# A change to a kernel

A Trainium2 kernel in raw Bass. Each change is traced through the code before it is run; then its result is given, and at the end why.

## The inputs

From the reference program:

~~~python
D_MODEL = 1024
BATCH = 1
SEQ = 512
DEPTH = 2
N_A_LAYERS = DEPTH // 2
N_B_LAYERS = DEPTH - N_A_LAYERS
S5_GROUP = 16
S5_GROUPS = D_MODEL // S5_GROUP
S5_STATE = 64
DT_MIN = 1e-3
DT_MAX = 1e-1
LAMBDA_RE_MAX = -1e-4
HEAD_DIM = 64
N_Q_HEADS = D_MODEL // HEAD_DIM
N_KV_HEADS = 4
Q_PER_KV = N_Q_HEADS // N_KV_HEADS
WINDOW = 128
BLOCK = 128
D_FF = 4 * D_MODEL
NORM_EPS = 1e-5
kernel_name = "yoco_s5_swa_sink_hybrid"
_drawn_inputs = setup_inputs
def setup_inputs(seed: int = 0) -> dict:
    key = jax.random.key(seed)
    ks = jax.random.split(key, 26)
    f32 = jnp.float32
    nrm = lambda k, shape, s: jax.random.normal(k, shape, f32) * s
    G, P, GC, D = S5_GROUPS, S5_STATE, S5_GROUP, D_MODEL
    HQ = N_Q_HEADS * HEAD_DIM
    HKV = N_KV_HEADS * HEAD_DIM
    x = jax.random.normal(ks[0], (BATCH, SEQ, D), f32)
    norm_mix = 1.0 + nrm(ks[1], (DEPTH, D), 0.02)
    norm_mlp = 1.0 + nrm(ks[2], (DEPTH, D), 0.02)
    norm_kv = 1.0 + nrm(ks[3], (D,), 0.02)
    norm_final = 1.0 + nrm(ks[4], (D,), 0.02)
    s5_a_re = -0.5 + nrm(ks[5], (N_A_LAYERS, G, P), 0.01)
    s5_a_im = (jnp.pi * jnp.arange(P, dtype=f32))[None, None, :] + nrm(ks[6], (N_A_LAYERS, G, P), 0.01)
    s5_log_dt = jax.random.uniform(ks[7], (N_A_LAYERS, G), f32, math.log(DT_MIN), math.log(DT_MAX))
    s5_b_re = nrm(ks[8], (N_A_LAYERS, G, P, GC), (2.0 * GC) ** -0.5)
    s5_b_im = nrm(ks[9], (N_A_LAYERS, G, P, GC), (2.0 * GC) ** -0.5)
    s5_c_re = nrm(ks[10], (N_A_LAYERS, G, GC, P), P ** -0.5)
    s5_c_im = nrm(ks[11], (N_A_LAYERS, G, GC, P), P ** -0.5)
    s5_d = nrm(ks[12], (N_A_LAYERS, D), 1.0)
    s5_w_glu = nrm(ks[13], (N_A_LAYERS, D, 2 * D), D ** -0.5)
    s5_b_glu = nrm(ks[14], (N_A_LAYERS, 2 * D), 0.01)
    w_kv = nrm(ks[15], (D, 2 * HKV), D ** -0.5)
    b_kv = nrm(ks[16], (2 * HKV,), 0.01)
    w_q = nrm(ks[17], (N_B_LAYERS, D, HQ), D ** -0.5)
    b_q = nrm(ks[18], (N_B_LAYERS, HQ), 0.01)
    sinks = nrm(ks[19], (N_B_LAYERS, N_Q_HEADS), 0.5)
    w_o = nrm(ks[20], (N_B_LAYERS, HQ, D), HQ ** -0.5)
    b_o = nrm(ks[21], (N_B_LAYERS, D), 0.01)
    w_mlp_in = nrm(ks[22], (DEPTH, D, D_FF), D ** -0.5)
    w_mlp_out = nrm(ks[23], (DEPTH, D_FF, D), D_FF ** -0.5)
    return {"x": x, "norm_mix": norm_mix, "norm_mlp": norm_mlp, "norm_kv": norm_kv,
            "norm_final": norm_final, "s5_a_re": s5_a_re, "s5_a_im": s5_a_im,
            "s5_log_dt": s5_log_dt, "s5_b_re": s5_b_re, "s5_b_im": s5_b_im,
            "s5_c_re": s5_c_re, "s5_c_im": s5_c_im, "s5_d": s5_d, "s5_w_glu": s5_w_glu,
            "s5_b_glu": s5_b_glu, "w_kv": w_kv, "b_kv": b_kv, "w_q": w_q, "b_q": b_q,
            "sinks": sinks, "w_o": w_o, "b_o": b_o, "w_mlp_in": w_mlp_in,
            "w_mlp_out": w_mlp_out}
def setup_inputs(seed=0):
    import zlib
    import numpy as np
    out = dict(_drawn_inputs(seed))
    spreads = {}
    factors = {'norm_mix': 6.371,
     'norm_kv': 8.0,
     'norm_final': 8.074,
     's5_a_re': 64.0,
     's5_b_glu': 8.0,
     'b_kv': 46.775,
     'b_q': 8.0,
     'sinks': 64.0,
     'b_o': 46.278}
    for name, (base, spread) in spreads.items():
        noise = np.random.default_rng([zlib.crc32(name.encode()), seed]).standard_normal(out[name].shape)
        drawn = base * np.exp(spread * noise) if base else spread * noise
        out[name] = __import__('jax').numpy.asarray(drawn.astype(out[name].dtype))
    for name, factor in factors.items():
        out[name] = (out[name] * factor).astype(out[name].dtype)
    return out
~~~

## The kernel

This version passes the check below. Parts that the changes do not touch are left out, as marked.

~~~python
from contextlib import ExitStack
import numpy as np
import concourse.bass as bass
from concourse import mybir
F32 = mybir.dt.float32
F32R = mybir.dt.float32r
ALU = mybir.AluOpType
ACT = mybir.ActivationFunctionType
AX = mybir.AxisListType
P = 128
D = 1024
L = 512
KT = D // P
FF = 4 * D
NB_FF = FF // D
EPS = 1e-5
J = 8
NK = L // J
C = 16
G = D // C
S = 64
GP = G // 2
OCT = 8
NO = G // OCT
OGP = OCT // 2
HD = 64
NQ = 16
NKV = 4
BLK = 128
NBLK = L // BLK
QUADS = 4
LAM_MAX = -1e-4
U_GLU = 0
U_MLP = (U_GLU + 2 * KT, U_GLU + 2 * KT + 2 * NB_FF * KT + 4 + 2 * KT)
U_KV = U_MLP[0] + 2 * NB_FF * KT
U_Q = U_KV + 4
U_O = U_Q + KT
NU = U_MLP[1] + 2 * NB_FF * KT
assert U_O + KT == U_MLP[1] and U_GLU == 0
PRM = {}
# ... lines 41 to 43 left out
    PRM[_name] = (_at, _at + _n)
    _at += _n
N_PRM = _at
N_LAM = PRM["log_dt"][1]
NPOW = (J + 1) + J
CST = {}
_at = 0
for _name, _n in (("pow", NPOW), ("chunk", NK), ("keep", NK), ("same_step", P), ("ident", P), ("ones", P)):
    CST[_name] = (_at, _at + _n)
    _at += _n
N_CST = _at
COL = {}
_at = 0
for _name, _n in (("b_val", KT), ("b_gate", KT), ("g_mlp0", KT), ("g_kv", KT), ("g_q", KT), ("g_mlp1", KT),
                  ("g_out", KT), ("b_k", 2), ("b_q", KT), ("b_o", KT), ("b_v", NKV * HD), ("sink", NQ)):
    COL[_name] = (_at, _at + _n)
    _at += _n
N_COL = _at
H_MLP = (KT, KT + NB_FF * KT + KT)
H_O = KT + NB_FF * KT
SETUP_EXP, SETUP_PH, SETUP_POW, SETUP_MS = 4, 10, 25, 46
STAT_A = (1, 3, 4, 5)
TWO_PI = 6.283185
PI_ = 3.1415925
ROUND = 1.5 * 2.0 ** 23
def build(nc, panels, xu_d, x_d, prm_d, ddiag_d, cst_d, mask_d, col_d, out_d):
    ctx = ExitStack()
    with ctx:
        y_dram = nc.dram_tensor("y_scratch", (G, C, J, NK), F32, kind="Internal").ap()
        def sb(name, shape, dt=F32, where=ctx):
            return where.enter_context(nc.sbuf_tensor(name, shape, dt))
        def sem(name):
            return ctx.enter_context(nc.semaphore(name))
        h = sb("h", [P, KT, L])
        raw = sb("raw", [P, 2, D])
        early = ExitStack()
        w_tmp = sb("w_tmp", [P, 4, OGP, J + 1, C], where=early)
        early.close()
        w_hi = sb("w_hi", [P, 4, D], F32R)
        w_lo = sb("w_lo", [P, 4, D], F32R)
        cst = sb("cst", [P, N_CST])
        col = sb("col", [P, N_COL])
        acc = sb("acc", [P, L])
        rstd = sb("rstd", [P, L])
        rcol = sb("rcol", [P, NBLK])
        stat = sb("stat", [P, L])
        scol = sb("scol", [P, NBLK])
        gate_sb = sb("gate_sb", [P, 2])
        t1 = sb("t1", [P, L])
        t2 = sb("t2", [P, 2, L])
        s5 = ExitStack()
        prm = sb("prm", [P, N_PRM], where=s5)
        ddiag = sb("ddiag", [C, 2, GP, C], where=s5)
        small = sb("small", [P, 16, GP], where=s5)
        ph = sb("ph", [P, GP, NPOW], where=s5)
        mag = sb("mag", [P, GP, NPOW], where=s5)
        rnd = sb("rnd", [P, GP, NPOW], where=s5)
# ... lines 101 to 112 left out
        p_ri = sb("p_ri", [P, 2, 2, OGP, J, C], where=s5)
        u_sb = sb("u_sb", [P, 2, OCT, NK], where=s5)
        w_ri = sb("w_ri", [P, 2, 2, OGP, J + 1, C], where=s5)
        v_ri = sb("v_ri", [P, 2, 2, OGP, P], where=s5)
        k_out = sb("k_out", [C, 2, OGP, P], where=s5)
        toep = sb("toep", [P, 2, 2, OGP, P], where=s5)
        decay = sb("decay", [P, 2, 2, OGP, NK], where=s5)
        rc = sb("rc", [P, 2, OGP, NK], where=s5)
        rs = sb("rs", [P, 2, OGP, NK], where=s5)
        rb = sb("rb", [P, 2, OGP, NK], where=s5)
        st = sb("st", [P, 2, 2, OGP, NK + 1], where=s5)
        y_sb = sb("y_sb", [P, 2, OCT * NK], where=s5)
        xy = sb("xy", [P, G, NK], where=s5)
        s5.close()
        hid = sb("hid", [P, 2, 2, KT, L], F32R)
# ... lines 128 to 138 left out
        s_sb = sb("s_sb", [P, 2, 4, 2 * BLK], where=over)
        mask = sb("mask", [P, NBLK, 2 * BLK], where=over)
        mx = sb("mx", [P, 2, 4], where=over)
        negm = sb("negm", [P, 2, 4], where=over)
        sm = sb("sm", [P, 2, 4], where=over)
        es = sb("es", [P, 2, 4], where=over)
        den = sb("den", [P, 2, 4], where=over)
        rden = sb("rden", [P, 2, 4], where=over)
        over.close()
        ps = ctx.enter_context(nc.psum_tensor("ps", [P, 8, 512], F32))
        s_lam, s_prm, s_cst, s_h, s_col, s_mask, s_dd = (sem(n) for n in (
            "lam_in", "prm_in", "cst_in", "h_in", "col_in", "mask_in", "ddiag_in"))
        s_xu = [sem(f"xu_in{c}") for c in range(4)]
        raw_in = [sem("raw_in0"), sem("raw_in1")]
        w_hi_done, w_split = sem("w_hi_done"), sem("w_split")
        unit_done, bank_free = sem("unit_done"), sem("bank_free")
        setup_v, setup_a = sem("setup_v"), sem("setup_a")
        frame_v, frame_a = sem("frame_v"), sem("frame_a")
        sq_ready, sq_used = sem("sq_ready"), sem("sq_used")
        zeroed, passed = sem("zeroed"), sem("passed")
        p_step, p_done = sem("p_step"), sem("p_done")
        u_step, u_done, u_copied = sem("u_step"), sem("u_done"), sem("u_copied")
        w_step, w_done = sem("w_step"), sem("w_done")
        t_mm, k_mm, b_mm, y_mm = sem("t_mm"), sem("k_mm"), sem("b_mm"), sem("y_mm")
        v_evac, k_evac, k_diag = sem("v_evac"), sem("k_evac"), sem("k_diag")
        b_read, rot, st_done = sem("b_read"), sem("rot"), sem("st_done")
        t_in = [sem("toep_in0"), sem("toep_in1")]
        gelu_done = sem("gelu_done")
        y_out = [sem("y_out0"), sem("y_out1")]
        y_back = [sem("y_back0"), sem("y_back1")]
        y_hi, y_lo = sem("y_hi"), sem("y_lo")
        sig_done, glu_val = sem("sig_done"), sem("glu_val")
        h_added, sq_tmp, sq_acc = sem("h_added"), sem("sq_tmp"), sem("sq_acc")
        n_hi, n_lo = sem("n_hi"), sem("n_lo")
        stat_mm, stat_v, stat_a = sem("stat_mm"), sem("stat_v"), sem("stat_a")
        stat_col_mm, stat_c = sem("stat_col_mm"), sem("stat_c")
        hid_t, hid_sq, hid_hi, hid_lo = sem("hid_t"), sem("hid_sq"), sem("hid_hi"), sem("hid_lo")
        kv_tmp, kv_done, pads = sem("kv_tmp"), sem("kv_done"), sem("pads")
        q_tmp, q_done = sem("q_tmp"), sem("q_done")
        q_staged, s_mm, s_masked, m_step = sem("q_staged"), sem("s_mm"), sem("s_masked"), sem("m_step")
        p_exp, es_done, den_done, rden_done = sem("p_exp"), sem("es_done"), sem("den_done"), sem("rden_done")
        pt_mm, pt_v, pt_a = sem("pt_mm"), sem("pt_v"), sem("pt_a")
        o_mm, o_norm, ot_mm, ot_hi, ot_lo = sem("o_mm"), sem("o_norm"), sem("ot_mm"), sem("ot_hi"), sem("ot_lo")
        out_t, out_s = sem("out_tile"), sem("out_stored")
        def wait(eng, s, value):
            if not (isinstance(value, int) and value <= 0):
                eng.wait_ge(s, value)
        def C_(name):
            a, b = CST[name]
            return cst[:, a:b]
        def COLS(name):
            a, b = COL[name]
            return col[:, a:b]
        def PR(name):
            a, b = PRM[name]
            return prm[:, a:b]
        def octets(eng, stages, frame=None, frame_end=None, late=None):
            if frame:
                frame(0)
            if frame_end:
                frame_end(0)
            for o in range(-1, 2):
                for stage, lag in stages:
                    if 0 <= o - lag:
                        stage(o - lag, (o - lag) % 2)
                if frame and o == -1:
                    frame(1)
                if frame_end and o == -1:
                    frame_end(1)
            with eng.Fori(1, NO // 2 - 1) as i:
                if frame:
                    frame(i + 1)
                for s in range(2):
                    for stage, lag in stages:
                        stage(2 * i + (s - lag), (s - lag) % 2)
                if frame_end:
                    frame_end(i + 1)
            for o in range(NO - 2, NO + 1):
                if o == NO and late:
                    late()
                for stage, lag in stages:
                    if o - lag < NO:
                        stage(o - lag, (o - lag) % 2)
        def swapped_first(ahead, here):
            def ahead_(o, q):
                if not (isinstance(o, int) and o == 1):
                    ahead(o, q)
            def here_(o, q):
                here(o, q)
                if isinstance(o, int) and o == 0:
                    ahead(1, 1)
            return [(ahead_, -1), (here_, 0)]
        ident, ones = C_("ident"), C_("ones")
        block = ctx.enter_context(nc.Block())
        @block.sync
        def _(sp):
            sp.dma_start(prm[:, 0:N_LAM], prm_d[:, 0:N_LAM]).then_inc(s_lam, 16)
            sp.dma_start(cst[:], cst_d).then_inc(s_cst, 16)
            for c in range(4):
                part = slice(2 * c * OCT, (2 * c + 2) * OCT)
                sp.dma_start(xy[:, part, :], xu_d[:, part, :]).then_inc(s_xu[c], 16)
            sp.dma_start(prm[:, N_LAM:], prm_d[:, N_LAM:]).then_inc(s_prm, 16)
            sp.dma_start(ddiag[:], ddiag_d).then_inc(s_dd, 16)
            sp.dma_start(col[:], col_d).then_inc(s_col, 16)
            for s in range(2):
                sp.dma_start(raw[:, s, :], panels[s]).then_inc(raw_in[s], 16)
            sp.dma_start(h[:], x_d).then_inc(s_h, 16)
            def toeplitz(o, q):
                wait(sp, k_diag, o + 1)
                wait(sp, zeroed, 3)
                for j in range(J):
                    sp.dma_start(toep[j * C:(j + 1) * C, q, :, :, j * C:].rearrange("p e g n -> p (e g) n"),
                                 k_out[:, :, :, 0:(J - j) * C].rearrange("p e g n -> p (e g) n")
                                 ).then_inc(t_in[q], 16)
            def turn(o, q):
                wait(sp, gelu_done, o + 1)
                for j in range(J):
                    sp.dma_start(y_dram[bass.ds(o * OCT, OCT), :, j, :].rearrange("g c k -> c g k"),
                                 y_sb[j * C:(j + 1) * C, q, :].rearrange("c (g k) -> c g k", g=OCT)
                                 ).then_inc(y_out[q], 16)
                wait(sp, y_out[q], 16 * J * (o // 2 + 1))
                sp.dma_start(xy[:, bass.ds(o * OCT, OCT), :].rearrange("p g k -> p (g k)"),
                             y_dram[bass.ds(o * OCT, OCT)].rearrange("g c j k -> (g c) (j k)")
                             ).then_inc(y_back[q], 16)
            def next_panels():
                for u in (2, 3):
                    wait(sp, w_split, u - 1)
                    sp.dma_start(raw[:, u % 2, :], panels[u]).then_inc(raw_in[u % 2], 16)
            octets(sp, [(toeplitz, 0), (turn, 1)], late=next_panels)
            wait(sp, y_lo, KT)
            sp.dma_start(mask[:], mask_d).then_inc(s_mask, 16)
            with sp.Fori(2, NU // 2) as i:
                for s in range(2):
                    sp.wait_ge(w_split, 2 * i + s - 1)
                    sp.sem_inc(passed, 1)
                    sp.wait_ge(unit_done, 2 * i + s - 3)
                    sp.sem_inc(passed, 1)
                    sp.dma_start(raw[:, s, :], panels[2 * i + s]).then_inc(raw_in[s], 16)
            for m in range(KT):
                wait(sp, out_t, m + 1)
                sp.dma_start(out_d[m], h[:, m, :]).then_inc(out_s, 16)
            sp.wait_ge(out_s, 16 * KT)
        @block.gpsimd
        def _(pool):
            def gate():
                nc.gpsimd.tensor_tensor(gate_sb[:, 0:1], gate_sb[:, 1:2], gate_sb[:, 1:2], ALU.mult)
            nc.gpsimd.memset(gate_sb[:], 0.0).then_inc(zeroed, 1)
            wait(pool, zeroed, 1)
            nc.gpsimd.memset(st[:], 0.0).then_inc(zeroed, 1)
            nc.gpsimd.memset(toep[:], 0.0).then_inc(zeroed, 1)
            def readout(o, q):
                c_re = prm[:, bass.ds(PRM["c_re"][0] + o * OGP * C, OGP * C)].rearrange(
                    "p (g c) -> p g c", c=C).unsqueeze(2).to_broadcast([P, OGP, J + 1, C])
                c_im = prm[:, bass.ds(PRM["c_im"][0] + o * OGP * C, OGP * C)].rearrange(
                    "p (g c) -> p g c", c=C).unsqueeze(2).to_broadcast([P, OGP, J + 1, C])
                def lam(table):
                    return table[:, bass.ds(o * OGP, OGP), 0:J + 1].unsqueeze(3).to_broadcast([P, OGP, J + 1, C])
# ... lines 296 to 299 left out
                pool.wait_ge(w_step, 4 * o + 4)
                wait(pool, y_mm, o - 1)
                gate()
                nc.gpsimd.tensor_tensor(w_ri[:, q], w_tmp[:, 0:3:2], w_tmp[:, 1:4:2], ALU.add).then_inc(w_done, 1)
                r8 = mag[:, bass.ds(o * OGP, OGP), J:J + 1].to_broadcast([P, OGP, NK])
                for ri in range(2):
                    ins = nc.gpsimd.tensor_tensor(decay[:, q, ri], r8,
                                                  C_("keep").unsqueeze(1).to_broadcast([P, OGP, NK]), ALU.mult)
                ins.then_inc(w_done, 1)
# ... lines 309 to 312 left out
            readout(0, 0)
            wait(pool, sq_ready, NO)
            for o in range(NO):
                part = xy[:, o * OCT:(o + 1) * OCT, :]
                nc.gpsimd.tensor_tensor(part, part, PR("g_in")[:, o * OCT:(o + 1) * OCT].unsqueeze(2).to_broadcast(
                    [P, OCT, NK]), ALU.mult).then_inc(u_step, 1)
            readout(1, 1)
            with pool.Fori(1, NO // 2) as i:
                readout(2 * i, 0)
                readout(2 * i + 1, 1)
            wait(pool, w_done, 2 * NO)
            with pool.Fori(0, NU // 4) as i:
                for s in range(4):
# ... lines 326 to 329 left out
                    pool.wait_ge(w_hi_done, 4 * i + s + 1)
                    nc.gpsimd.tensor_tensor(w_lo[:, s, :], raw[:, s % 2, :], w_hi[:, s, :].bitcast(F32),
                                            ALU.subtract).then_inc(w_split, 1)
        @block.scalar
        def _(a):
            act_fn = nc.scalar.activation
            wait(a, s_lam, 16)
            act_fn(small[:, 0], PR("log_dt"), ACT.Exp).then_inc(setup_a, 1)
            wait(a, setup_v, SETUP_EXP)
            act_fn(small[:, 4], small[:, 3], ACT.Tanh, scale=0.5).then_inc(setup_a, 1)
            act_fn(mag[:], mag[:], ACT.Exp).then_inc(setup_a, 1)
            wait(a, setup_v, SETUP_PH)
            act_fn(l_im[:], ph[:], ACT.Sin, scale=TWO_PI).then_inc(setup_a, 1)
            act_fn(l_re[:], ph[:], ACT.Sin, scale=PI_).then_inc(setup_a, 1)
            for o in range(NO):
                wait(a, s_xu[o // 2], 16)
                wait(a, sq_used, o - 1)
                act_fn(y_sb[:, o % 2, :], xy[:, o * OCT:(o + 1) * OCT, :].rearrange("p g k -> p (g k)"),
                       ACT.Square).then_inc(sq_ready, 1)
            wait(a, setup_v, SETUP_MS)
            act_fn(rstd_u[:, 0], rstd_u[:, 1], ACT.Sqrt).then_inc(setup_a, 1)
            def frame(c):
                wait(a, frame_v, 5 * c + 3)
                pairs = bass.ds(8 * c, 8)
                act_fn(sink_[:, pairs], phk[:], ACT.Sin, scale=TWO_PI).then_inc(frame_a, 1)
                act_fn(cosk[:, pairs], phk[:], ACT.Sin, scale=PI_).then_inc(frame_a, 1)
            def copy_u(o, q):
                wait(a, u_done, o + 1)
                wait(a, b_mm, o - 1)
                act_fn(u_sb[:, q].rearrange("p g k -> p (g k)"),
                       xy[:, bass.ds(o * OCT, OCT), :].rearrange("p g k -> p (g k)"), ACT.Copy).then_inc(u_copied, 1)
            def evacuate_v(o, q):
                wait(a, t_mm, o + 1)
                act_fn(v_ri[:, q].rearrange("p r g n -> p r (g n)"), ps[:, 0:2, :], ACT.Copy).then_inc(v_evac, 1)
            def evacuate_k(o, q):
                wait(a, k_mm, o + 1)
                wait(a, t_in[1 - q], 16 * J * ((o + 1) // 2))
                act_fn(k_out[:].rearrange("p e g n -> p e (g n)"), ps[0:C, 2:4, :], ACT.Copy).then_inc(k_evac, 1)
            def gelu(o, q):
                wait(a, y_mm, o + 1)
                wait(a, y_out[1 - q], 16 * J * ((o + 1) // 2))
                act_fn(y_sb[:, q, :].rearrange("p (g e k) -> p e g k", e=2, k=NK),
                       ps[:, 5:7, 0:OGP * NK].rearrange("p e (g k) -> p e g k", k=NK),
                       ACT.Gelu_apprx_tanh).then_inc(gelu_done, 1)
            octets(a, [(copy_u, -1), *swapped_first(evacuate_v, evacuate_k), (gelu, 1)], frame)
            for o in range(NO):
                wait(a, y_back[o % 2], 16 * (o // 2 + 1))
                act_fn(hid[:, 0, 0, o, :], xy[:, o * OCT:(o + 1) * OCT, :].rearrange("p g k -> p (g k)"),
                       ACT.Copy).then_inc(y_hi, 1)
            def norm_hi(added, m, outs):
                wait(a, h_added, added)
                for g, dst in outs:
                    act_fn(dst[:, 0, bass.ds(m, 1), :].rearrange("p a n -> p (a n)"),
                           h[:, bass.ds(m, 1), :].rearrange("p a n -> p (a n)"),
                           ACT.Copy, scale=col[:, bass.ds(COL[g][0] + m, 1)]).then_inc(n_hi, 1)
            def root(n):
                wait(a, stat_v, 2 * n + 2)
                act_fn(rstd[:], stat[:], ACT.Sqrt).then_inc(stat_a, 1)
            wait(a, s_h, 16)
            wait(a, s_col, 16)
            with a.Fori(0, KT // 2) as i:
                for e in range(2):
                    a.wait_ge(unit_done, 4 * i + 2 * e + 2)
                    act_fn(t2[:, e, :], ps[:, 2 * e + 1, :], ACT.Sigmoid,
                           bias=col[:, bass.ds(COL["b_gate"][0] + 2 * i + e, 1)]).then_inc(sig_done, 1)
                    norm_hi(2 * i + e + 1, 2 * i + e, [("g_mlp0", act)])
            def mlp(layer):
                n0 = H_MLP[layer]
                root(0 if layer == 0 else 2)
                def hidden(b, par):
                    for m in range(KT):
                        n = NB_FF * KT * layer + KT * b + m
                        a.wait_ge(hid_sq, n + 1)
                        act_fn(hid[:, par, 0, m, :], t2[:, m % 2, :], ACT.Copy).then_inc(hid_hi, 1)
                with a.Fori(0, NB_FF // 2) as i:
                    hidden(2 * i, 0)
# ... lines 406 to 411 left out
            wait(a, stat_c, 2)
            act_fn(rcol[:], scol[:], ACT.Sqrt).then_inc(stat_a, 1)
            def stage(n, u):
                q = u % 2
                Q = QUADS * n + u
                wait(a, q_done, KT)
                wait(a, pads, 1)
                wait(a, s_mm, Q - 1)
                for e in range(2):
                    r = slice(64 * e, 64 * e + 64)
                    act_fn(qstage[r, q, e:e + 3:2, :], qT[r, 2 * u:2 * u + 2, bass.ds(n * BLK, BLK)],
                           ACT.Copy, scale=HD ** -0.5).then_inc(q_staged, 1)
            def exps(n, u):
                q = u % 2
                Q = QUADS * n + u
                a.wait_ge(m_step, 4 * Q + 4)
                act_fn(es[:, q, :], sm[:, q, :], ACT.Exp).then_inc(es_done, 1)
                for i in range(4):
                    act_fn(s_sb[:, q, i, :], s_sb[:, q, i, :], ACT.Exp, bias=negm[:, q, i:i + 1],
                           accum_out=den[:, q, i:i + 1]).then_inc(p_exp, 1)
            def turned(n, u):
                q = u % 2
                Q = QUADS * n + u
                a.wait_ge(pt_mm, Q + 1)
                act_fn(pT[:, q, 0:2].rearrange("p i b n -> p (i b n)"), ps[:, 4, :], ACT.Copy).then_inc(pt_a, 1)
            def o_hi(n, u):
                q = u % 2
                Q = QUADS * n + u
                a.wait_ge(ot_mm, Q + 1)
                act_fn(hid[:, 0, 0, 2 * u:2 * u + 2, bass.ds(n * BLK, BLK)],
                       ps[:, 7, q * 256:q * 256 + 256].rearrange("p (t n) -> p t n", t=2),
                       ACT.Copy).then_inc(ot_hi, 1)
            skewed(a, [(turned, 2), (stage, -1), (o_hi, 3), (exps, 0)], lambda: stage(0, 0))
            with a.Fori(0, KT) as m:
# ... lines 446 to 449 left out
        def _(v):
            tt, ts, stt = nc.vector.tensor_tensor, nc.vector.tensor_scalar, nc.vector.scalar_tensor_tensor
            count = [0]
            def link(ins):
                count[0] += 1
                ins.then_inc(setup_v, 1)
                v.wait_ge(setup_v, count[0])
            def sm_(i):
                return small[:, i]
            def turns(dst, tmp):
                link(ts(tmp, dst, ROUND, ROUND, ALU.add, ALU.subtract))
                link(tt(dst, dst, tmp, ALU.subtract))
# ... lines 462 to 517 left out
            link(tt(x_im[:], x_im[:], tmp, ALU.add))
            wait(v, sq_used, NO)
            link(nc.vector.tensor_reduce(rstd_u[:, 0], ps[:, 7, :].rearrange("p (g k) -> p k g", k=NK), AX.X, ALU.add))
            link(ts(rstd_u[:, 0], rstd_u[:, 0], 1.0 / D, EPS, ALU.mult, ALU.add))
# ... lines 522 to 525 left out
            wait(v, s_prm, 16)
            def frame(c):
                pairs = bass.ds(8 * c, 8)
                wait(v, frame_a, 2 * c)
                tt(phk[:], small[:, 6, pairs].unsqueeze(2).to_broadcast([P, 8, NK]),
                   C_("chunk").unsqueeze(1).to_broadcast([P, 8, NK]), ALU.mult).then_inc(frame_v, 1)
                v.wait_ge(frame_v, 5 * c + 1)
                ts(phr[:], phk[:], ROUND, ROUND, ALU.add, ALU.subtract).then_inc(frame_v, 1)
                v.wait_ge(frame_v, 5 * c + 2)
                tt(phk[:], phk[:], phr[:], ALU.subtract).then_inc(frame_v, 1)
            def frame_end(c):
                pairs = bass.ds(8 * c, 8)
                v.wait_ge(frame_a, 2 * c + 2)
                tt(cosk[:, pairs], cosk[:, pairs], cosk[:, pairs], ALU.mult).then_inc(frame_v, 1)
                v.wait_ge(frame_v, 5 * c + 4)
                ts(cosk[:, pairs], cosk[:, pairs], -2.0, 1.0, ALU.mult, ALU.add).then_inc(frame_v, 1)
            def project(o, q):
                def b(name):
                    return prm[:, bass.ds(PRM[name][0] + o * OGP * C, OGP * C)].rearrange(
                        "p (g c) -> p g c", c=C).unsqueeze(2).to_broadcast([P, OGP, J, C])
                def x(table):
                    return table[:, bass.ds(o * OGP, OGP), :].unsqueeze(3).to_broadcast([P, OGP, J, C])
# ... lines 548 to 558 left out
            def inputs(o, q):
                wait(v, u_step, o + 1)
                part = xy[:, bass.ds(o * OCT, OCT), :]
                tt(part, part, rstd_u[:, 0].unsqueeze(1).to_broadcast([P, OCT, NK]), ALU.mult).then_inc(u_done, 1)
            def run_states(o, q):
                cos = cosk[:, bass.ds(o * OGP, OGP), :].rearrange("p g k -> p (g k)").unsqueeze(1).to_broadcast([P, 2, OGP * NK])
                sin = sink_[:, bass.ds(o * OGP, OGP), :].rearrange("p g k -> p (g k)").unsqueeze(1).to_broadcast([P, 2, OGP * NK])
                def flat(t):
                    return t.rearrange("p r g k -> p r (g k)")
# ... lines 568 to 570 left out
                wait(v, st_done, 2 * o)
                wait(v, b_mm, o + 1)
                tt(flat(rc[:]), b, cos, ALU.mult).then_inc(rot, 1)
                tt(flat(rs[:]), b, sin, ALU.mult).then_inc(b_read, 1)
# ... lines 575 to 588 left out
                wait(v, zeroed, 3)
                wait(v, y_mm, o - 1)
                tt(st[:, q, 0, :, 1:], rc[:, 0], rs[:, 1], ALU.subtract).then_inc(st_done, 1)
                tt(st[:, q, 1, :, 1:], rs[:, 0], rc[:, 1], ALU.add).then_inc(st_done, 1)
                wait(v, k_evac, o + 1)
                tt(k_out[:, :, :, 0:C], k_out[:, :, :, 0:C],
                   ddiag[:, :, bass.ds(o * OGP, OGP), :], ALU.add).then_inc(k_diag, 1)
            octets(v, [(inputs, -1), (project, -1), (run_states, 0)], frame, frame_end)
            for o in range(NO):
                wait(v, y_hi, o + 1)
                tt(hid[:, 0, 1, o, :], xy[:, o * OCT:(o + 1) * OCT, :].rearrange("p g k -> p (g k)"),
                   hid[:, 0, 0, o, :].bitcast(F32), ALU.subtract).then_inc(y_lo, 1)
            def tile(t, m):
                return t[:, bass.ds(m, 1), :].rearrange("p a n -> p (a n)")
            def normed(added, norm, n_base, m, outs):
                v.wait_ge(h_added, added)
                tt(t1[:], tile(h, m), tile(h, m), ALU.mult).then_inc(sq_tmp, 1)
                v.wait_ge(sq_tmp, norm * KT + m + 1)
                v.wait_ge(sq_acc, norm * (KT + 1) + m + 1)
                tt(acc[:], acc[:], t1[:], ALU.add).then_inc(sq_acc, 1)
                for i, (g, dst) in enumerate(outs):
                    v.wait_ge(n_hi, n_base + i + 1)
                    stt(tile(dst[:, 1], m), tile(h, m), col[:, bass.ds(COL[g][0] + m, 1)],
                        tile(dst[:, 0], m).bitcast(F32), ALU.mult, ALU.subtract).then_inc(n_lo, 1)
            def inverse(n, cols=False):
                wait(v, stat_mm, n + 1)
                if cols:
# ... lines 616 to 638 left out
            def mlp(layer):
# ... lines 640 to 642 left out
                def hidden(b, par):
                    for m in range(KT):
                        U = base + m + (0 if isinstance(b, int) and b == 0 else 2 * KT * b - KT)
                        n = NB_FF * KT * layer + KT * b + m
                        v.wait_ge(unit_done, U + 1)
                        stt(t1[:], ps[:, m % 4, :], 0.0, rstd[:], ALU.max, ALU.mult).then_inc(bank_free, 1)
                        v.wait_ge(bank_free, 4 + U + 1)
                        tt(t2[:, m % 2, :], t1[:], t1[:], ALU.mult).then_inc(hid_sq, 1)
                        v.wait_ge(hid_hi, n + 1)
                        tt(hid[:, par, 1, m, :], t2[:, m % 2, :], hid[:, par, 0, m, :].bitcast(F32),
                           ALU.subtract).then_inc(hid_lo, 1)
                def output(b, last):
                    U0 = base + 2 * KT * b + (KT if last else 2 * KT)
                    a0 = n0 + KT * b
                    with v.Fori(0, KT // 4) as i:
                        for s in range(4):
# ... lines 659 to 662 left out
                            v.wait_ge(bank_free, 4 + U0 + 1 + m)
                            v.sem_inc(h_added, 1)
                            if last and layer == 0:
                                normed(a0 + m + 1, 1, KT + 2 * m, m, [("g_kv", act), ("g_q", hid[:, 0])])
# ... lines 667 to 669 left out
                with v.Fori(0, NB_FF // 2 - 1) as i:
                    hidden(2 * i + 1, 1)
                    output(2 * i, False)
                    hidden(2 * i + 2, 0)
                    output(2 * i + 1, False)
                hidden(NB_FF - 1, 1)
                output(NB_FF - 2, False)
                output(NB_FF - 1, True)
            mlp(0)
            inverse(1, cols=True)
            wait(v, stat_a, STAT_A[1])
            nc.vector.memset(kT[:, :, 0:BLK], 0.0).then_inc(pads, 1)
# ... lines 682 to 688 left out
            for t in range(2):
# ... lines 690 to 694 left out
                v.wait_ge(kv_done, 2 + 4 * (t + 1))
                v.sem_inc(bank_free, 1)
            wait(v, kv_done, 10)
            nc.vector.memset(qstage[:], 0.0).then_inc(pads, 1)
# ... lines 699 to 707 left out
            def maxima(n, u):
                q = u % 2
                Q = QUADS * n + u
# ... lines 711 to 721 left out
            def denominators(n, u):
                q = u % 2
                Q = QUADS * n + u
                v.wait_ge(p_exp, 4 * Q + 4)
                tt(den[:, q], den[:, q], es[:, q], ALU.add).then_inc(den_done, 1)
                v.wait_ge(den_done, Q + 1)
                nc.vector.reciprocal(rden[:, q], den[:, q]).then_inc(rden_done, 1)
            def turned(n, u):
                q = u % 2
                Q = QUADS * n + u
                v.wait_ge(pt_mm, Q + 1)
                ts(pT[:, q, 2:4].rearrange("p i b n -> p (i b n)"), ps[:, 5, :], 1.0, None, ALU.mult).then_inc(pt_v, 1)
            def normalize(n, u):
                q = u % 2
                Q = QUADS * n + u
                v.wait_ge(o_mm, Q + 1)
                v.wait_ge(rden_done, Q + 1)
                tt(o_sb[:, q], ps[:, 6, q * 256:q * 256 + 256].rearrange("p (i d) -> p i d", d=HD),
                   rden[:, q].unsqueeze(2).to_broadcast([P, 4, HD]), ALU.mult).then_inc(o_norm, 1)
            def o_low(n, u):
                q = u % 2
                Q = QUADS * n + u
                v.wait_ge(ot_hi, Q + 1)
                tt(hid[:, 0, 1, 2 * u:2 * u + 2, bass.ds(n * BLK, BLK)],
                   ps[:, 7, q * 256:q * 256 + 256].rearrange("p (t n) -> p t n", t=2),
                   hid[:, 0, 0, 2 * u:2 * u + 2, bass.ds(n * BLK, BLK)].bitcast(F32),
                   ALU.subtract).then_inc(ot_lo, 1)
            skewed(v, [(turned, 2), (maxima, 0), (normalize, 2), (denominators, 1), (o_low, 3)])
            with v.Fori(0, KT // 4) as i:
                for s in range(4):
# ... lines 752 to 755 left out
                    v.wait_ge(bank_free, 4 + U_O + 1 + m)
                    v.sem_inc(h_added, 1)
                    normed(H_O + m + 1, 2, 3 * KT + m, m, [("g_mlp1", act)])
            mlp(1)
# ... lines 760 to 764 left out
        def _(pe):
            mm, turn = nc.tensor.matmul, nc.tensor.transpose
            wait(pe, s_cst, 16)
            for o in range(NO):
                wait(pe, sq_ready, o + 1)
                mm(ps[:, 7, :], C_("same_step"), y_sb[:, o % 2, :], start=(o == 0), stop=(o == NO - 1)
                   ).then_inc(sq_used, 1)
            def fold(o, q):
                wait(pe, p_done, o + 1)
                wait(pe, v_evac, o)
                for ri in range(2):
                    for g in range(OGP):
                        last = turn(ps[:, ri, g * P:(g + 1) * P], p_ri[:, q, ri, g].rearrange("p j c -> p (j c)"), ident)
                last.then_inc(t_mm, 1)
            def sums(o, q):
                wait(pe, v_evac, o + 1)
                wait(pe, u_copied, o + 1)
                wait(pe, b_read, o)
                for g in range(OGP):
                    for e in range(2):
                        for ri in range(2):
                            last = mm(ps[64 * e:64 * e + 64, 4, (ri * OGP + g) * NK:(ri * OGP + g + 1) * NK],
                                      v_ri[:, q, ri, g, 64 * e:64 * e + 64], u_sb[:, q, 2 * g + e, :],
                                      start=True, stop=True)
                last.then_inc(b_mm, 1)
            def lags(o, q):
                wait(pe, w_done, 2 * o + 1)
                wait(pe, k_evac, o)
                pe.sem_inc(passed, 1)
                for g in range(OGP):
                    for e in range(2):
                        r = slice(64 * e, 64 * e + 64)
                        for ri in range(2):
                            last = mm(ps[0:C, 2 + e, g * P:(g + 1) * P], p_ri[r, q, ri, g, J - 1, :],
                                      w_ri[r, q, ri, g, 0:J, :].rearrange("p j c -> p (j c)"),
                                      start=(ri == 0), stop=(ri == 1))
                last.then_inc(k_mm, 1)
            def outputs(o, q):
                wait(pe, t_in[q], 16 * J * (o // 2 + 1))
                wait(pe, st_done, 2 * o + 2)
                wait(pe, gelu_done, o)
                for g in range(OGP):
                    for e in range(2):
                        r = slice(64 * e, 64 * e + 64)
                        out = ps[:, 5 + e, g * NK:(g + 1) * NK]
                        mm(out, toep[:, q, e, g, :], xy[:, bass.ds(o * OCT + 2 * g + e, 1), :].rearrange("p g k -> p (g k)"), start=True, stop=False)
                        for ri in range(2):
                            last = mm(out, w_ri[r, q, ri, g, 1:J + 1, :].rearrange("p j c -> p (j c)"),
                                      st[r, q, ri, g, 0:NK], start=False, stop=(ri == 1))
                last.then_inc(y_mm, 1)
            octets(pe, [(sums, 0), *swapped_first(fold, lags), (outputs, 1)])
            def unit(U, s, x, ready=None):
                pe.wait_ge(w_split, U + 1)
                pe.wait_ge(bank_free, U + 1)
                for k in range(KT):
                    if ready is not None:
                        wait(pe, ready[0], ready[1] + ready[2] * k)
                    w = slice(k * P, (k + 1) * P)
                    mm(ps[:, s, :], w_hi[:, s, w], x[:, 0, k, :], start=(k == 0), stop=False)
                    mm(ps[:, s, :], w_hi[:, s, w], x[:, 1, k, :], start=False, stop=False)
                    last = mm(ps[:, s, :], w_lo[:, s, w], x[:, 0, k, :], start=False, stop=(k == KT - 1))
                last.then_inc(unit_done, 1)
            def units(n, U0, x, ready=None):
                with pe.Fori(0, n // 4) as i:
                    for s in range(4):
                        unit(U0 + 4 * i + s, s, x, ready)
            def stats(norm):
                wait(pe, sq_acc, (norm + 1) * (KT + 1))
                mm(ps[:, 7, :], ones, acc[:], start=True, stop=True).then_inc(stat_mm, 1)
            def mlp(layer):
                base = U_MLP[layer]
                n_lo0 = 0 if layer == 0 else 3 * KT
                for s in range(4):
                    unit(base + s, s, act, (n_lo, n_lo0 + 1, 1))
                    if s == 0:
                        stats(2 * layer)
                units(4, base + 4, act)
                def second(b, U0, par):
                    pe.wait_ge(hid_lo, NB_FF * KT * layer + KT * b + KT)
                    units(KT, U0, hid[:, par])
# ... lines 845 to 852 left out
            for pair in ((0, 1), (2, 3)):
                pe.wait_ge(w_split, pair[1] + 1)
                pe.wait_ge(bank_free, 4)
                for k in range(KT):
                    wait(pe, y_lo, k + 1)
                    w = slice(k * P, (k + 1) * P)
                    for s in pair:
                        mm(ps[:, s, :], w_hi[:, s, w], hid[:, 0, 0, k, :], start=(k == 0), stop=False)
                        mm(ps[:, s, :], w_hi[:, s, w], hid[:, 0, 1, k, :], start=False, stop=False)
                        last = mm(ps[:, s, :], w_lo[:, s, w], hid[:, 0, 0, k, :], start=False, stop=(k == KT - 1))
                        if k == KT - 1:
                            last.then_inc(unit_done, 1)
            units(2 * KT - 4, U_GLU + 4, hid[:, 0])
            mlp(0)
            for t in range(2):
                unit(U_KV + t, t, act, (n_lo, KT + 1, 2))
                if t == 0:
                    stats(1)
                    for n in range(NBLK):
                        last = mm(ps[:, 6, n:n + 1], acc[:, n * P:(n + 1) * P], ones[:, 0:1], start=True, stop=True)
                    last.then_inc(stat_col_mm, 1)
            for t in range(2):
# ... lines 875 to 877 left out
                for n in range(NBLK):
                    tok = slice(n * P, (n + 1) * P)
                    for k in range(KT):
                        w = slice(k * P, (k + 1) * P)
                        mm(ps[:, s, tok], act[:, 0, k, tok], w_hi[:, s, w], start=(k == 0), stop=False)
                        mm(ps[:, s, tok], act[:, 0, k, tok], w_lo[:, s, w], start=False, stop=False)
                        last = mm(ps[:, s, tok], act[:, 1, k, tok], w_hi[:, s, w], start=False, stop=(k == KT - 1))
                last.then_inc(unit_done, 1)
            units(KT, U_Q, hid[:, 0], (n_lo, KT + 2, 2))
            def scores(n, u):
                q = u % 2
                Q = QUADS * n + u
# ... lines 890 to 895 left out
                for i in range(4):
                    last = mm(ps[:, 2 * q + i // 2, (i % 2) * 2 * BLK:(i % 2 + 1) * 2 * BLK], qstage[:, q, i, :],
                              kT[:, u // 2, bass.ds(n * BLK, 2 * BLK)], start=True, stop=True)
                last.then_inc(s_mm, 1)
            def turn_p(n, u):
                q = u % 2
                Q = QUADS * n + u
                pe.wait_ge(p_exp, 4 * Q + 4)
                wait(pe, pt_a, Q)
                wait(pe, pt_v, Q)
                for i in range(4):
                    for b in range(2):
                        at = (i % 2) * 2 * BLK + b * BLK
                        last = turn(ps[:, 4 + i // 2, at:at + BLK], s_sb[:, q, i, b * BLK:(b + 1) * BLK], ident)
                last.then_inc(pt_mm, 1)
            def mix(n, u):
                q = u % 2
                Q = QUADS * n + u
# ... lines 914 to 916 left out
                for i in range(4):
                    kvh = 2 * (u // 2) + i % 2
                    for b in range(2):
                        last = mm(ps[:, 6, q * 256 + i * HD:q * 256 + (i + 1) * HD], pT[:, q, i, b, :],
                                  v_sb[:, bass.ds(n + b, 1), kvh * HD:(kvh + 1) * HD].rearrange("p a d -> p (a d)"),
                                  start=(b == 0), stop=(b == 1))
                last.then_inc(o_mm, 1)
            def turn_o(n, u):
                q = u % 2
                Q = QUADS * n + u
                pe.wait_ge(o_norm, Q + 1)
                wait(pe, ot_lo, Q)
                for t in range(2):
                    last = turn(ps[:, 7, q * 256 + t * P:q * 256 + (t + 1) * P],
                                o_sb[:, q, 2 * t:2 * t + 2, :].rearrange("p e d -> p (e d)"), ident)
                last.then_inc(ot_mm, 1)
            skewed(pe, [(scores, 0), (mix, 2), (turn_o, 3), (turn_p, 1)])
# ... lines 934 to 937 left out
def skewed(eng, stages, before=None):
    last = QUADS * NBLK
# ... lines 940 to 954 left out
def _feature_rows(a):
    return a.T.reshape(KT, P, L).transpose(1, 0, 2)
def _panels(w):
    n = w.shape[1] // P
    return w.reshape(KT, P, n, P).transpose(2, 1, 0, 3).reshape(n, P, KT * P)
def kernel(**inputs):
# ... lines 961 to 964 left out
    def states(a):
        a = a.reshape((GP, 2, S) + a.shape[2:])
        return np.moveaxis(a, 0, 2).reshape((P, GP) + a.shape[3:])
    def cols(a):
        return a.reshape(-1, P).T
    def rows(a):
        return np.broadcast_to(a, (P, a.size))
# ... lines 972 to 977 left out
    def mlp(layer):
        w_in = _panels(f["w_mlp_in"][layer])
        w_out = [_panels(f["w_mlp_out"][layer][b * D:(b + 1) * D]) for b in range(NB_FF)]
        order = [w_in[0:KT]]
        for b in range(1, NB_FF):
            order += [w_in[b * KT:(b + 1) * KT], w_out[b - 1]]
        order.append(w_out[NB_FF - 1])
        return [p for block in order for p in block]
# ... lines 986 to 1022 left out
    arrays = {k + "_in": np.ascontiguousarray(v) for k, v in arrays.items()}
    nc = bacc.Bacc("TRN2", target_bir_lowering=False, num_devices=1)
    aps = [nc.dram_tensor(k, v.shape, F32, kind="ExternalInput").ap() for k, v in arrays.items()]
    out = nc.dram_tensor("out", (KT, P, L), F32, kind="ExternalOutput").ap()
# ... lines 1027 to 1030 left out
~~~

## The check

Each version is built for the chip and then run in the instruction-level simulator with its race detector on. The run must end, and the outputs must be finite and agree with the reference within bounds. A version can fail by a data race, a semaphore race, a deadlock, NaN or inf, wrong values, a read of memory that it has not written, or a refusal by the build. The simulator fills memory that was never written with NaN and refuses most reads of bytes that still belong to an earlier tile. The race detector takes semaphore waits and drains, with what follows from them, as order. Queue order serves between TensorE's matmuls and transposes, except in the row-tile case below; on another engine it does not order a compute instruction's write after an earlier compute instruction's read, whatever the distance. It also counts as data races, when nothing orders them, two engines on one PSUM bank and 32-partition quadrant, reads included; two matmuls from different row tiles of one tiling mode into one bank and quadrant; and two Pool instructions in which different Q7 cores both read or both write the same 16 partitions, the cores being counted from each operand's start partition. A wait on an engine's compute instruction covers its earlier compute instructions. Most reads of SBUF or PSUM bytes last written under another tensor's name are refused, padding included.

## Change 1, to the kernel above

~~~diff
--- before.py
+++ after.py
@@ -69,7 +69,6 @@
 def build(nc, panels, xu_d, x_d, prm_d, ddiag_d, cst_d, mask_d, col_d, out_d):
     ctx = ExitStack()
     with ctx:
-        y_dram = nc.dram_tensor("y_scratch", (G, C, J, NK), F32, kind="Internal").ap()
         def sb(name, shape, dt=F32, where=ctx):
             return where.enter_context(nc.sbuf_tensor(name, shape, dt))
         def sem(name):
@@ -164,8 +163,7 @@
         b_read, rot, st_done = sem("b_read"), sem("rot"), sem("st_done")
         t_in = [sem("toep_in0"), sem("toep_in1")]
         gelu_done = sem("gelu_done")
-        y_out = [sem("y_out0"), sem("y_out1")]
-        y_back = [sem("y_back0"), sem("y_back1")]
+        y_evac, y_turned = sem("y_evac"), sem("y_turned")
         y_hi, y_lo = sem("y_hi"), sem("y_lo")
         sig_done, glu_val = sem("sig_done"), sem("glu_val")
         h_added, sq_tmp, sq_acc = sem("h_added"), sem("sq_tmp"), sem("sq_acc")
@@ -213,7 +211,7 @@
                         stage(2 * i + (s - lag), (s - lag) % 2)
                 if frame_end:
                     frame_end(i + 1)
-            for o in range(NO - 2, NO + 1):
+            for o in range(NO - 2, NO + 2):
                 if o == NO and late:
                     late()
                 for stage, lag in stages:
@@ -250,21 +248,11 @@
                     sp.dma_start(toep[j * C:(j + 1) * C, q, :, :, j * C:].rearrange("p e g n -> p (e g) n"),
                                  k_out[:, :, :, 0:(J - j) * C].rearrange("p e g n -> p (e g) n")
                                  ).then_inc(t_in[q], 16)
-            def turn(o, q):
-                wait(sp, gelu_done, o + 1)
-                for j in range(J):
-                    sp.dma_start(y_dram[bass.ds(o * OCT, OCT), :, j, :].rearrange("g c k -> c g k"),
-                                 y_sb[j * C:(j + 1) * C, q, :].rearrange("c (g k) -> c g k", g=OCT)
-                                 ).then_inc(y_out[q], 16)
-                wait(sp, y_out[q], 16 * J * (o // 2 + 1))
-                sp.dma_start(xy[:, bass.ds(o * OCT, OCT), :].rearrange("p g k -> p (g k)"),
-                             y_dram[bass.ds(o * OCT, OCT)].rearrange("g c j k -> (g c) (j k)")
-                             ).then_inc(y_back[q], 16)
             def next_panels():
                 for u in (2, 3):
                     wait(sp, w_split, u - 1)
                     sp.dma_start(raw[:, u % 2, :], panels[u]).then_inc(raw_in[u % 2], 16)
-            octets(sp, [(toeplitz, 0), (turn, 1)], late=next_panels)
+            octets(sp, [(toeplitz, 0)], late=next_panels)
             wait(sp, y_lo, KT)
             sp.dma_start(mask[:], mask_d).then_inc(s_mask, 16)
             with sp.Fori(2, NU // 2) as i:
@@ -355,7 +343,7 @@
                 act_fn(cosk[:, pairs], phk[:], ACT.Sin, scale=PI_).then_inc(frame_a, 1)
             def copy_u(o, q):
                 wait(a, u_done, o + 1)
-                wait(a, b_mm, o - 1)
+                wait(a, y_mm, o - 1)
                 act_fn(u_sb[:, q].rearrange("p g k -> p (g k)"),
                        xy[:, bass.ds(o * OCT, OCT), :].rearrange("p g k -> p (g k)"), ACT.Copy).then_inc(u_copied, 1)
             def evacuate_v(o, q):
@@ -365,15 +353,21 @@
                 wait(a, k_mm, o + 1)
                 wait(a, t_in[1 - q], 16 * J * ((o + 1) // 2))
                 act_fn(k_out[:].rearrange("p e g n -> p e (g n)"), ps[0:C, 2:4, :], ACT.Copy).then_inc(k_evac, 1)
+            y_rows = y_sb[0:NK].rearrange("p a n -> p (a n)")
+            def evacuate_y(o, q):
+                wait(a, y_mm, o + 1)
+                wait(a, y_turned, o)
+                for e in range(2):
+                    act_fn(y_rows.rearrange("p (j g e c) -> p e g j c", j=J, g=OGP, e=2)[:, e],
+                           ps[0:NK, 5 + e, :].rearrange("p (g j c) -> p g j c", j=J, c=C), ACT.Copy).then_inc(y_evac, 1)
             def gelu(o, q):
-                wait(a, y_mm, o + 1)
-                wait(a, y_out[1 - q], 16 * J * ((o + 1) // 2))
-                act_fn(y_sb[:, q, :].rearrange("p (g e k) -> p e g k", e=2, k=NK),
-                       ps[:, 5:7, 0:OGP * NK].rearrange("p e (g k) -> p e g k", k=NK),
+                wait(a, y_turned, o + 1)
+                act_fn(xy[:, bass.ds(o * OCT, OCT), :].rearrange("p g k -> p (g k)"), ps[:, 7, :],
                        ACT.Gelu_apprx_tanh).then_inc(gelu_done, 1)
-            octets(a, [(copy_u, -1), *swapped_first(evacuate_v, evacuate_k), (gelu, 1)], frame)
+            ahead, here = swapped_first(evacuate_v, evacuate_k)
+            octets(a, [(copy_u, 0), (evacuate_y, 2), ahead, here, (gelu, 2)], frame)
             for o in range(NO):
-                wait(a, y_back[o % 2], 16 * (o // 2 + 1))
+                wait(a, gelu_done, o + 1)
                 act_fn(hid[:, 0, 0, o, :], xy[:, o * OCT:(o + 1) * OCT, :].rearrange("p g k -> p (g k)"),
                        ACT.Copy).then_inc(y_hi, 1)
             def norm_hi(added, m, outs):
@@ -802,17 +796,28 @@
             def outputs(o, q):
                 wait(pe, t_in[q], 16 * J * (o // 2 + 1))
                 wait(pe, st_done, 2 * o + 2)
-                wait(pe, gelu_done, o)
+                wait(pe, y_evac, 2 * o)
                 for g in range(OGP):
                     for e in range(2):
                         r = slice(64 * e, 64 * e + 64)
-                        out = ps[:, 5 + e, g * NK:(g + 1) * NK]
-                        mm(out, toep[:, q, e, g, :], xy[:, bass.ds(o * OCT + 2 * g + e, 1), :].rearrange("p g k -> p (g k)"), start=True, stop=False)
+                        gg = 2 * g + e
+                        out = ps[0:NK, 5 + e, g * P:(g + 1) * P]
+                        mm(out, u_sb[:, q, gg, :], toep[:, q, e, g, :], start=True, stop=False)
                         for ri in range(2):
-                            last = mm(out, w_ri[r, q, ri, g, 1:J + 1, :].rearrange("p j c -> p (j c)"),
-                                      st[r, q, ri, g, 0:NK], start=False, stop=(ri == 1))
+                            last = mm(out, st[r, q, ri, g, 0:NK],
+                                      w_ri[r, q, ri, g, 1:J + 1, :].rearrange("p j c -> p (j c)"),
+                                      start=False, stop=(ri == 1))
                 last.then_inc(y_mm, 1)
-            octets(pe, [(sums, 0), *swapped_first(fold, lags), (outputs, 1)])
+            def turn_y(o, q):
+                wait(pe, y_evac, 2 * o + 2)
+                wait(pe, gelu_done, o)
+                pe.sem_inc(passed, 1)
+                for j in range(J):
+                    last = turn(ps[:, 7, j * NK:(j + 1) * NK],
+                                y_sb[0:NK].rearrange("p a n -> p (a n)")[:, j * P:(j + 1) * P], ident[0:NK, 0:NK])
+                last.then_inc(y_turned, 1)
+            ahead, here = swapped_first(fold, lags)
+            octets(pe, [ahead, (sums, 0), here, (turn_y, 2), (outputs, 1)])
             def unit(U, s, x, ready=None):
                 pe.wait_ge(w_split, U + 1)
                 pe.wait_ge(bank_free, U + 1)
~~~

### Trace

1. Hunks in order.
 - `y_dram` goes; `y_out` and `y_back` give way to `y_evac` and `y_turned`.
 - The tail of `octets` gains a trip, o=9.
 - SP loses `turn`.
 - `copy_u` waits on `y_mm` in place of `b_mm` and moves from lag -1 to 0.
 - ACT gains `evacuate_y` (banks 5, 6 to `y_sb[0:64]`); `gelu` now goes from bank 7 to `xy`.
 - The `hid` copies wait on `gelu_done`.
 - PE `outputs` swaps its operands and reads `u_sb`; `turn_y` writes bank 7; the PE stage order changes.

2. Trips. With NO=8, PE step o runs fold(o+1), sums(o), lags(o), turn_y(o-2), outputs(o-1). Step 0 is sums(0), lags(0), fold(1), because `ahead_` skips o=1. ACT step o runs copy_u(o), evacuate_y(o-2), evacuate_v(o+1), evacuate_k(o), gelu(o-2). The Fori covers steps 2 to 5 and the tail 6 to 9. At step 8: turn_y(6), outputs(7); evacuate_y(6), gelu(6). At step 9: turn_y(7); evacuate_y(7), gelu(7). Every octet gets each stage once. The other engines find `o - lag < NO` false at o=9, and `late` fires only at o==8.

3. Do the shapes and values hold? `mm(out, u_sb[:, q, gg, :], toep[...])` has K=128, M=64, N=128, giving [64,128], the transpose of the old product. The state term is `st` [64,64] against `w_ri` [64,128], the same transpose. Four g of 128 fp32 columns make 512, one bank. In each bank a g group ends before the next `start=True`, so clearing the bank's bits costs nothing. The copied u equals the xy octet formerly read.

4. Layout. `evacuate_y` takes ps column g·128+j·16+c to y_rows column j·128+g·32+e·16+c; 8·4·2·16=1024, the whole row of both slots. `turn_y` takes 128 columns for j and writes [128,64] at column j·64. The partition is (2g+e)·16+c and the free index (j k), just what the DRAM turn delivered. The identity is [64,64], matching K=64. Gelu after a transpose is elementwise, so values agree.

5. Row tiles. Bank 5 gets K=128 matmuls and K=64 at row 0; bank 6 gets K=128 and K=64 at row 64. Within one bank the two have different tiling modes, and the 64-row tiles of the two e values never share a bank. Bank 7 gets only row-0 transposes during the loop. No two row tiles of one mode meet in one bank and quadrant.

6. `u_sb` reuse: copy_u(2) overwrites slot 0, read by sums(0) and outputs(0). `wait(a, y_mm, o - 1)` asks for 1, outputs(0)'s increment, which also covers sums(0). At o=7 it asks for 6, outputs(5). Closed.

7. `v_ri` after the stage swap: evacuate_v(2) writes slot 0 at ACT step 1, perhaps while sums(1) runs. sums(1) reads slot 1. sums(0) precedes fold(2) on PE, and evacuate_v(2) waits for `t_mm` 3. Fold(2) itself waits `v_evac` 2, so banks 0 and 1 are drained.

8. `y_sb` is now one buffer. evacuate_y(o) waits `y_turned` o, so turn_y(o-1) has read it; turn_y(o) waits `y_evac` 2o+2, both halves. For o=0 the older Square data was read by PE's setup matmuls, which `y_mm` 1 covers. PE reads only partitions 0-63, all written.

9. Banks 5 and 6: outputs(o) waits `y_evac` 2o, the two reads of octet o-1; evacuate_y(o) waits `y_mm` o+1. Bank 7: turn_y(o) waits `gelu_done` o, and gelu(o) waits `y_turned` o+1. Could turn_y(0) meet DVE's setup reduction of bank 7? ACT's Sqrt waits `setup_v` at SETUP_MS before any evacuate_y, so `y_evac` 2 carries that order. Later `stats(0)` follows `y_lo`, hence every gelu.

10. `xy`: gelu(o) overwrites what copy_u(o) read on the same engine, and queue order is not enough there. copy_u increments `u_copied`, sums(o) waits for it, turn_y(o) comes later on PE, and gelu(o) waits `y_turned` o+1. That closes the write after read. DVE's `inputs` write was already waited on through `u_done`. The `hid` copy has `wait(a, gelu_done, o + 1)` for its own engine's earlier write.

11. Deadlock? Step 1: ACT copy_u(1), evacuate_v(2), evacuate_k(1); PE fold(2) needs `v_evac` 2, present after step 0; outputs(0) needs `t_in[0]` 128 and `st_done` 2, from DVE run_states(0). Step 2: copy_u(2) needs `y_mm` 1, given at PE step 1; turn_y(0) needs `y_evac` 2, earlier in ACT step 2; gelu(0) needs `y_turned` 1, after lags(2), which needs only `k_evac` 2 and `w_done` 5. DVE run_states(2) needs `y_mm` 1. A middle trip, step 5: outputs(4) needs `y_evac` 8, from evacuate_y(3) at ACT step 5, before which stands only copy_u(5) with `y_mm` 4, PE step 4. The frames at loop i=1 need DVE past step 1, which needs only ACT step 1. At the end evacuate_y(7) needs `y_mm` 8 and `y_turned` 7, both from PE step 8; turn_y(7) then needs `y_evac` 16 and `gelu_done` 7. No cycle.

12. Waits lost with `turn`. Could toeplitz(o+2) share `t_in[q]` with unfinished toeplitz(o)? It waits `k_diag` o+3; run_states(o+2) waits `y_mm` o+1, and outputs(o) had waited for the whole `t_in[q]`. The same chain protects `toep[q]`. `k_out` keeps its `t_in[1 - q]` wait. Semaphores `y_evac` and `y_turned` each have one incrementing engine, and no printed line waits on `passed`.

13. Overlap: `hid` lies over the s5 tensors. Its first copy follows gelu(7) in ACT's queue, which waited `y_turned` 8, so PE is through with `u_sb`, `toep`, `w_ri`, `st` and `y_sb`; Pool, DVE and DMA readers were ordered before by `w_done`, `st_done` and `t_in`. The mask DMA waits `y_lo` KT, after all xy reads. Nothing grows.

14. The omitted lines of `project`, `run_states` and `readout` hold waits not visible here. For `p_ri`, run_states(o-2) already waited `k_evac` o-1 before project(o), so lags(o-2) is done regardless of them, and the earlier fold too.

15. The riskiest access is gelu writing `xy` over copy_u's input, closed by `wait(a, y_turned, o + 1)` through `u_copied`. No fault was found; the forecast is a pass, with residual doubt in the omitted lines.

Verdict before the run: it passes the check (chance of passing: 88 in 100).

### Result

The version passed the check.

## Why change 1 passed

A near version failed with a data race:

~~~text
PsumBankConflict: PSUM bank conflict (core 0): PE WRITE(ps) and the earlier PE WRITE(ps) both use PSUM bank 5, partitions 0-31, and nothing orders them: the earlier instruction is PE instruction #99 and engine PE is only synchronized with PE instructions through #56. PSUM collision: two Tensor Engine matmuls from different row tiles (stationary operands at SBUF partitions 0 and 64, tiling mode 64x64) write the same PSUM bank quadrant (partitions 0-63 and 0-63) without ordering. The PE array runs different row tiles of one tiling mode concurrently; on trn2 this is NRT error 1004 (PSUM_COLLISION) at 4 or more fp32 columns per matmul and silently wrong sums at 1-2 columns.
[cut]
~~~

From that version to this one:

~~~diff
--- before.py
+++ after.py
@@ -358,6 +358,7 @@
                 wait(a, y_mm, o + 1)
                 wait(a, y_turned, o)
-                act_fn(y_rows.rearrange("p (j g c) -> p g j c", j=J, g=OCT),
-                       ps[0:NK, 5:7, :].rearrange("p a (g j c) -> p (a g) j c", j=J, c=C), ACT.Copy).then_inc(y_evac, 1)
+                for e in range(2):
+                    act_fn(y_rows.rearrange("p (j g e c) -> p e g j c", j=J, g=OGP, e=2)[:, e],
+                           ps[0:NK, 5 + e, :].rearrange("p (g j c) -> p g j c", j=J, c=C), ACT.Copy).then_inc(y_evac, 1)
             def gelu(o, q):
                 wait(a, y_turned, o + 1)
@@ -796,10 +797,10 @@
                 wait(pe, t_in[q], 16 * J * (o // 2 + 1))
                 wait(pe, st_done, 2 * o + 2)
-                wait(pe, y_evac, o)
+                wait(pe, y_evac, 2 * o)
                 for g in range(OGP):
                     for e in range(2):
                         r = slice(64 * e, 64 * e + 64)
                         gg = 2 * g + e
-                        out = ps[0:NK, 5 + gg // 4, (gg % 4) * P:(gg % 4 + 1) * P]
+                        out = ps[0:NK, 5 + e, g * P:(g + 1) * P]
                         mm(out, u_sb[:, q, gg, :], toep[:, q, e, g, :], start=True, stop=False)
                         for ri in range(2):
@@ -809,5 +810,5 @@
                 last.then_inc(y_mm, 1)
             def turn_y(o, q):
-                wait(pe, y_evac, o + 1)
+                wait(pe, y_evac, 2 * o + 2)
                 wait(pe, gelu_done, o)
                 pe.sem_inc(passed, 1)
~~~

The easiest place to break is `outputs`. For each octet it issues state matmuls with K=64 whose row tile starts at partition 0 for e=0 and at 64 for e=1. Swapping the operands gives each a 64-row output, so both run in mode 64x64.

The deciding rule comes from the message and the PSUM skill page: two row tiles of one tiling mode may not write one bank and quadrant unordered, since TensorE queue order does not cover row tiles. `out = ps[0:NK, 5 + e, g * P:(g + 1) * P]` sends all 64-row tiles at row 0 to bank 5 and all those at row 64 to bank 6.

The near version had `5 + gg // 4`, with gg = 2g + e. Bank 5 then took gg 0 to 3, both values of e. The message names bank 5, stationary operands at partitions 0 and 64, and mode 64x64; the pair is likely a state matmul of one e and one of the other.

The evacuation follows the new placement with one copy per e, so `y_evac` rises by two per octet and the waits become `2 * o` and `2 * o + 2`. Each copy feeds every second group of `y_rows`, which keeps the values in place.

The trace in hindsight. The forecast was right. Step 5 decided it: "the 64-row tiles of the two e values never share a bank", which is exactly what the near version lacked. Step 15 nevertheless named the `xy` overwrite as riskiest.

Step 11 is false in "which needs only ACT step 1": DVE's step 1 also waits, in `run_states(1)`, on `b_mm` 2 from `sums(1)`, and in `inputs(2)` on `u_step` 3 from Pool. Both are available without a later ACT step, so its "No cycle" stands.

Step 9 rests on left-out setup lines for the place of the bank 7 reduction before `SETUP_MS`; step 14 names left-out waits and closes `p_ri` from printed ones. The pass settles these doubts for the simulator; a chip run is not run.

To carry over. When matmul operands are swapped so that K=64 products at partitions 0 and 64 get 64-row outputs, check that the output's bank index follows the row tile, and that the evacuation and its semaphore counts follow the same index.
